# Hybrid attention layer with compressed keys and a gated feed-forward block

A Trainium2 kernel in Tile, and a series of changes to it. Each change is traced through the code, then its result is given.

The kernel keeps activations transposed and splits most fp32 matmul operands into a high and a low float32r part, so that three TensorE products stand for one. `PLAN` lays out the attention phase step by step: projections, score and softmax passes, and the compressed branch, with results mixed into `mixh` and `mixl`. The output projection fills `h1t` through transposes, and the feed-forward block then runs 22 units, each as seven half-size products over three PSUM banks, before the down projection and the final norm. ScalarE, VectorE and GpSimd share copies and elementwise work, and loads are issued from the sync queue. Order comes from tracked reads and writes of tiles and from pool slots, which tiles of one tag take in code order.

## The kernel

This version passes the check below.

~~~python
import math
from contextlib import ExitStack
import numpy as np
import concourse.bass as bass
import concourse.tile as tile
from concourse import mybir
from concourse.masks import make_identity
from concourse._compat import with_exitstack
F32 = mybir.dt.float32
F32R = mybir.dt.float32r
AF = mybir.ActivationFunctionType
ALU = mybir.AluOpType
P = 128
S = 512
D = 1024
NT = S // P
KT = D // P
DH = 64
NA = 8
NBH = 8
NPAIR = 4
NCMP = 32
CSTRIDE = 16
FFN = 2816
NJ = FFN // P
EPS = 1e-6
BIG = 1e30
TW = 640
WC = 512
RB = 32
LAST = 4
DELAY = 3
ORDER = [('a', 0), ('a', 1), ('b', 0), ('a', 2), ('b', 1), ('b', 2), ('a', 3), ('b', 3)]
BANKS = {"S": 2, "PT": 3, "O": 1, "proj": 2}
BUFS = {"w_raw": 3, "w_hl": 5, "pf": 2, "P": 2, "T": 2, "mf": 1, "oc": 1, "g": 2, "h1": 4, "pair": 1, "raw2": 4, "hl2": 2, "xe": 2, "xf": 1, "q": 6, "y": 2}
ENG = {"0": "apav", "ob": "ap", "s": "vvvp", "w": "avap", "m": "vp", "o0": "av", "b0": "vpvp", "v0": "vv", "r0":
    "avav", "c0": "vp", "o1": "vv", "q1": "vpap", "k1": "apvp", "b1": "vpap", "v1": "av", "r1": "apap", "c1": "ap",
    "o2": "vv", "q2": "apap", "k2": "vvap", "b2": "vvap", "o3": "ap", "q3": "avvv", "k3": "vpav", "b3": "vpav", "o4":
    "vp", "o5": "ap", "o6": "vp", "o7": "vp", "gu": "avav", "h": "vav",
    "d": "av", "t": "aavavaaa", "c": "v"}
MISC = {"qh": "a", "ql": "v", "kh": "a", "kl": "v", "mh": "a", "ml": "p", "rl": "v", "l0": "v", "l1": "v", "l2":
    "v", "l3": "v", "tr": "v", "tq": "v", "tk": "v", "tb": "v", "ts": "p", "tw": "v", "fh": "v", "oa": "v"}
PLAN = ("r0 b0 A00 r1 A01 c0 q1 k1 s c1 A10 w A11 v1 q2 v0 m B00s C0 B00w B01s k2 B01w b1 A20 A21 C1 b2 B10s "
        "B10w B11s o2 B11w b3 C2 B20s o1 B20w o6 B21s k3 q3 o4 B21w o3 A30 A31 C3 o7 o5 B30s o0 B30w B31s "
        "B31w")
@with_exitstack
def tile_hybrid_layer(ctx: ExitStack, tc: tile.TileContext, xT, w_qk0, w_t, w_av, w_vb, w_o, w_gu, w_d,
                      rel, pos2, cw1, cb1, cw2, gT, gf_row, oh, cmask, out):
    nc = tc.nc
    PS = bass.MemoryType.PSUM
    const = ctx.enter_context(tc.tile_pool(name="const", bufs=1))
    act = ctx.enter_context(tc.tile_pool(name="act", bufs=1))
    ws = ctx.enter_context(tc.tile_pool(name="ws", bufs=2))
    psum = ctx.enter_context(tc.tile_pool(name="psum", bufs=2, space=PS))
    dram = ctx.enter_context(tc.tile_pool(name="dram", bufs=1, space=bass.MemoryType.DRAM))
    def bank(tag):
        return psum.tile([P, 512], F32, name=tag, bufs=BANKS[tag])
    engines = {"a": nc.scalar, "v": nc.vector, "p": nc.gpsimd}
    def copy(e, out, in_):
        if e == "a":
            nc.scalar.copy(out, in_)
        else:
            engines[e].tensor_copy(out, in_)
    def tt(e, out, in0, in1, op):
        engines[e].tensor_tensor(out=out, in0=in0, in1=in1, op=op)
    def split(src, n, hi, lo):
        raw = ws.tile([P, WC], F32, name="w_raw", bufs=BUFS["w_raw"])
        nc.sync.dma_start(raw[:, :n], src)
        w = ws.tile([P, 2, WC], F32R, name="w_hl", bufs=BUFS["w_hl"])
        copy(hi, w[:, 0, :n], raw[:, :n])
        engines[lo].tensor_tensor(out=w[:, 1, :n], in0=raw[:, :n], in1=w[:, 0, :n].bitcast(F32), op=ALU.subtract)
        return w
    def mm3(ps, w, sl, xh, xl, first, last, skip=False):
        nc.tensor.matmul(ps, w[:, 0, sl], xh, start=first, stop=False, skip_group_check=skip)
        nc.tensor.matmul(ps, w[:, 0, sl], xl, start=False, stop=False, skip_group_check=skip)
        nc.tensor.matmul(ps, w[:, 1, sl], xh, start=False, stop=last, skip_group_check=skip)
    def mm3x(ps, xh, xl, w, sl, first, last):
        nc.tensor.matmul(ps, xh, w[:, 0, sl], start=first, stop=False)
        nc.tensor.matmul(ps, xh, w[:, 1, sl], start=False, stop=False)
        nc.tensor.matmul(ps, xl, w[:, 0, sl], start=False, stop=last)
    ident = const.tile([P, P], F32, name="ident")
    make_identity(nc, ident)
    ones = const.tile([P, P], F32, name="ones")
    nc.vector.memset(ones, 1.0)
    ii = const.tile([P, 64], F32, name="ii")
    nc.vector.tensor_tensor(out=ii, in0=ident[:, 0:64], in1=ident[:, 64:128], op=ALU.add)
    g_sb = const.tile([P, 2, KT], F32, name="g_sb")
    nc.sync.dma_start(g_sb, gT.rearrange("p (a k) -> p a k", a=2))
    cb_sb = const.tile([P, 2], F32, name="cb_sb")
    cw2_sb = const.tile([P, 3, DH], F32, name="cw2_sb")
    pos_sb = const.tile([P, 2, CSTRIDE], F32, name="pos_sb")
    cm_sb = const.tile([P, NT, NCMP], F32, name="cm_sb")
    rstd_t = const.tile([P, NT], F32, name="rstd_t")
    nrstd_t = const.tile([P, NT], F32, name="nrstd_t")
    gates = const.tile([P, NT, 24], F32, name="gates")
    nv = const.tile([P, NT], F32, name="nv")
    nt = const.tile([P, NT], F32, name="nt")
    def rsqrt_rows(parts, dst, pt):
        for t in range(NT):
            for n, a in enumerate(parts):
                nc.tensor.matmul(pt[:, t:t + 1], a[:, t * P:(t + 1) * P], ones[:, 0:1], start=n == 0,
                                 stop=n == len(parts) - 1)
        nc.vector.tensor_scalar(nv, pt[:, :NT], 1.0 / D, EPS, op0=ALU.mult, op1=ALU.add)
        nc.scalar.activation(nt, nv, AF.Sqrt)
        nc.vector.reciprocal(dst, nt)
        nc.vector.tensor_tensor(out=nt, in0=dst, in1=dst, op=ALU.mult)
        nc.vector.tensor_tensor(out=nt, in0=nt, in1=nv, op=ALU.mult)
        nc.vector.tensor_scalar(nt, nt, -0.5, 1.5, op0=ALU.mult, op1=ALU.add)
        nc.vector.tensor_tensor(out=dst, in0=dst, in1=nt, op=ALU.mult)
    def spread(rt, diag, ps):
        nc.vector.tensor_tensor(out=diag.rearrange("p (t c) -> p t c", t=NT),
                                in0=ident[:, None, :].to_broadcast([P, NT, P]),
                                in1=rt[:, :, None].to_broadcast([P, NT, P]), op=ALU.mult)
        nc.tensor.matmul(ps, ones, diag, start=True, stop=True)
        return ps
    ph1 = ExitStack()
    at = ph1.enter_context(tc.tile_pool(name="attn", bufs=2))
    rel_sb = const.tile([33, 16], F32, name="rel_sb")
    nc.sync.dma_start(rel_sb[0:32], rel)
    nc.vector.memset(rel_sb[32:33], 1.0)
    oh_sb = at.tile([33, 2, TW], F32, name="PTh")
    nc.sync.dma_start(oh_sb, oh.rearrange("b (a v) -> b a v", a=2))
    gd = dram.tile([16, RB, TW], F32, name="gd")
    gs = at.tile([16, 2, TW], F32, name="PTl")
    g1 = dram.tile([16, TW], F32, name="gh")
    warm = bank("S")
    for _ in range(12):
        nc.tensor.matmul(warm[:, :P], ones, ones, start=True, stop=True)
    for a in range(2):
        for c in range(2):
            pg = bank("proj")
            nc.tensor.matmul(pg[:16, :TW // 2], rel_sb, oh_sb[:, a, c * TW // 2:(c + 1) * TW // 2],
                             start=True, stop=True)
            nc.vector.tensor_copy(gs[:, a, c * TW // 2:(c + 1) * TW // 2], pg[:16, :TW // 2])
    nc.sync.dma_start(g1[0:8], gs[0:8, 0])
    nc.sync.dma_start(g1[8:16], gs[8:16, 1])
    xh = at.tile([P, KT, S], F32R, name="xh", bufs=1)
    xl = at.tile([P, KT, S], F32R, name="xl", bufs=1)
    acc = at.tile([P, S], F32, name="oc", bufs=BUFS["oc"])
    va = at.tile([P, NT, NA, P], F32R, name="va", bufs=1)
    vb = at.tile([P, NT, 4, P], F32R, name="vb", bufs=1)
    stat, ps_q, ps_k = bank("PT"), bank("PT"), bank("PT")
    ps_v = [bank("O"), bank("proj"), bank("proj"), bank("S")]
    wv = {}
    R1 = at.tile([P, S], F32, name="R1", bufs=1)
    def load(kt):
        xr = at.tile([P, S], F32, name="Qb", bufs=2)
        nc.sync.dma_start(xr, xT[kt * P:(kt + 1) * P, :])
        nc.scalar.activation(xh[:, kt], xr, AF.Copy, scale=g_sb[:, 0, kt:kt + 1])
        nc.vector.scalar_tensor_tensor(out=xl[:, kt], in0=xr, scalar=g_sb[:, 0, kt:kt + 1],
                                       in1=xh[:, kt].bitcast(F32), op0=ALU.mult, op1=ALU.subtract)
        wv[kt] = split(w_qk0[kt], 256, *ENG["0"][:2]), split(w_av[kt], 512, *ENG["0"][2:])
        if kt == 0:
            nc.scalar.activation(acc, xr, AF.Square)
        else:
            sq = at.tile([P, S], F32, name="PTh")
            nc.scalar.activation(sq, xr, AF.Square)
            nc.gpsimd.tensor_tensor(out=acc, in0=acc, in1=sq, op=ALU.add)
    def project_0(kt):
        for n, ps in enumerate((ps_q, ps_k)):
            mm3(ps, wv[kt][0], slice(n * P, (n + 1) * P), xh[:, kt], xl[:, kt], kt == 0, kt == KT - 1)
        for t in range(NT):
            tk = slice(t * P, (t + 1) * P)
            mm3x(ps_v[t], xh[:, kt, tk], xl[:, kt, tk], wv[kt][1], slice(0, 512), kt == 0, kt == KT - 1)
    for kt in range(KT):
        load(kt)
        if kt > 1:
            project_0(kt - 2)
    rsqrt_rows([acc], rstd_t, stat)
    nc.vector.tensor_scalar(nrstd_t, rstd_t, -1.0, None, op0=ALU.mult)
    diag = at.tile([P, S], F32, name="PTl")
    spread(rstd_t, diag, stat)
    nc.scalar.copy(R1, stat)
    project_0(KT - 2)
    project_0(KT - 1)
    def lay_bias(h):
        nc.sync.dma_start(gd[h:h + 1], g1[h:h + 1][:, None, :].to_broadcast([1, RB, TW]))
    def bias_table(h):
        t = at.tile([P, S], F32, name="T", bufs=BUFS["T"])
        for r in range(0, P, RB):
            ap = bass.AP(tensor=gd.tensor, offset=gd.offset + h * RB * TW + 127 - r, ap=[[TW - 1, RB], [1, S]])
            nc.sync.dma_start(t[r:r + RB], ap)
        return t
    def proj_t(i, tok):
        ps = bank("proj")
        for c in range(2):
            w = split(w_t[i, :, c * 512:(c + 1) * 512], 512, *ENG[tok][2 * c:2 * c + 2])
            for k in range(4):
                kt = 4 * c + k
                mm3(ps, w, slice(k * P, (k + 1) * P), xh[:, kt], xl[:, kt], kt == 0, kt == KT - 1)
        return ps
    def scaled(ps, scale, e="v"):
        f = at.tile([P, S], F32, name="pf", bufs=BUFS["pf"])
        if e == "v":
            nc.vector.scalar_tensor_tensor(out=f, in0=ps, scalar=scale, in1=R1, op0=ALU.mult, op1=ALU.mult)
        else:
            nc.scalar.activation(f, ps, AF.Copy, scale=scale)
            tt(e, f, f, R1, ALU.mult)
        return f
    def split_pair(f, hi, lo):
        n = at.tile([P, 2, S], F32R, name="pair", bufs=BUFS["pair"])
        copy(hi, n[:, 0], f)
        tt(lo, n[:, 1], f, n[:, 0].bitcast(F32), ALU.subtract)
        return n
    def place(dst, row, slot, n, s, part):
        nc.sync.dma_start(dst[row:row + 64, slot].bitcast(F32), n[64 * s:64 * s + 64, part].bitcast(F32))
    def make_q(ps, tag, bufs=1, e="v"):
        f = scaled(ps, -0.125, e)
        q = at.tile([P, 2, S], F32R, name=tag, bufs=bufs)
        n = split_pair(f, MISC["qh"], MISC["ql"])
        for s in range(2):
            place(q, 64 * s, s, n, s, 0)
            place(q, 64 - 64 * s, s, n, s, 1)
        return q
    KL = [at.tile([P, 2, S], F32R, name="KL%d" % n, bufs=1) for n in range(3)]
    for kl in KL:
        nc.gpsimd.memset(kl[64:128, 0].bitcast(F32), 0.0)
        nc.gpsimd.memset(kl[0:64, 1].bitcast(F32), 0.0)
    def make_k(ps, tag, which, bufs=1, e="v"):
        f = scaled(ps, 1.0, e)
        kd = at.tile([P, 2, S], F32R, name="KD" + tag, bufs=bufs)
        kl = KL[which]
        n = split_pair(f, MISC["kh"], MISC["kl"])
        for s in range(2):
            for row in (0, 64):
                place(kd, row, s, n, s, 0)
            place(kl, 64 * s, s, n, s, 1)
        return kd, kl
    def make_v(dst, ps, t):
        n = dst.shape[1]
        src = ps[:, :n * DH].rearrange("p (h d) -> p h d", d=DH)
        nc.scalar.activation(dst[:, :, 0:DH], src, AF.Copy, scale=rstd_t[:, t:t + 1])
        nc.vector.scalar_tensor_tensor(out=dst[:, :, DH:P], in0=src, scalar=rstd_t[:, t:t + 1],
                                       in1=dst[:, :, 0:DH].bitcast(F32), op0=ALU.mult, op1=ALU.subtract)
    def make_vb(t, ps):
        make_v(vb[:, t], ps, t)
        nc.scalar.activation(gates[:, t], ps[:, 256:280], AF.Exp, scale=nrstd_t[:, t:t + 1])
        nc.vector.tensor_scalar(gates[:, t], gates[:, t], 1.0, None, op0=ALU.add)
    def project_vb(ts, tok):
        tiles = [bank("proj") for _ in ts]
        for kt in range(KT):
            w = split(w_vb[kt], 280, *ENG[tok][:2])
            for t, ps in zip(ts, tiles):
                tk = slice(t * P, (t + 1) * P)
                mm3x(ps[:, :280], xh[:, kt, tk], xl[:, kt, tk], w, slice(0, 280), kt == 0, kt == KT - 1)
        for t, ps in zip(ts, tiles):
            make_vb(t, ps)
    mix2 = [[act.tile([P, KT // 2, S], F32R, name="act%d%d" % (x, c)) for c in range(2)] for x in range(2)]
    mixh, mixl = [[m[ft // 4][:, ft % 4] for ft in range(KT)] for m in mix2]
    PO = [0, 128, 384, 768]
    def attend(q, s, kd, kl, ks, T, v, o, gate, first, last):
        den = at.tile([P, NT], F32, name="den", bufs=4)
        mn = at.tile([P, NT], F32, name="mn", bufs=4)
        p = at.tile([P, 1280], F32, name="P", bufs=BUFS["P"])
        for group in ((3,), (2, 0), (1,)):
            sc = bank("S")
            for t in group:
                w = (t + 1) * P
                tk = slice(t * P, (t + 1) * P)
                sv = sc[:, S - w:] if t else sc[:, :w]
                nc.tensor.matmul(sv, q[:, s, tk], kd[:, ks, :w], start=True, stop=False)
                nc.tensor.matmul(sv, q[:, s, tk], kl[:, ks, :w], start=False, stop=True)
            for t in group:
                w = (t + 1) * P
                pp = p[:, PO[t]:PO[t] + w]
                sv = sc[:, S - w:] if t else sc[:, :w]
                nc.vector.tensor_tensor_reduce(out=pp, in0=sv, in1=T[:, S - w:], op0=ALU.add, op1=ALU.min,
                                               scale=1.0, scalar=3e38, accum_out=mn[:, t:t + 1])
                nc.scalar.activation(pp, pp, AF.Exp, bias=mn[:, t:t + 1], scale=-1.0, accum_out=den[:, t:t + 1])
        if gate is not None:
            nc.vector.scalar_tensor_tensor(out=den, in0=den, scalar=1e-30, in1=gates[:, :, gate], op0=ALU.max,
                                           op1=ALU.mult)
        nc.vector.reciprocal(den, den)
        ph = at.tile([P, 1664], F32R, name="PTh")
        pl = at.tile([P, 1664], F32R, name="PTl")
        for group in ((3,), (2, 0), (1,)):
            pt = bank("PT")
            for t in group:
                w = (t + 1) * P
                pp = p[:, PO[t]:PO[t] + w]
                nc.gpsimd.tensor_scalar(pp, pp, den[:, t:t + 1], 1.0, op0=ALU.mult, op1=ALU.mult)
                pv = pt[:, S - w:] if t else pt[:, :w]
                for kb in range(t + 1):
                    nc.tensor.transpose(pv[:, kb * P:(kb + 1) * P], pp[:, kb * P:(kb + 1) * P], ident)
            for t in group:
                w = (t + 1) * P
                pv = (pt[:, S - w:] if t else pt[:, :w]).rearrange("p (b c) -> p b c", c=P)
                ov = [bass.AP(tensor=x.tensor, offset=x.offset + P * t, ap=[x.ap[0], [384, t + 1], [1, P]])
                      for x in (ph, pl)]
                if MISC["l%d" % t] == "p":
                    pp = p[:, PO[t]:PO[t] + w].rearrange("p (b c) -> p b c", c=P)
                    nc.scalar.copy(pp, pv)
                    pv = pp
                nc.scalar.copy(ov[0], pv)
                tt(MISC["l%d" % t], ov[1], pv, ov[0].bitcast(F32), ALU.subtract)
        for x, kb in ((0, 0), (0, 3), (1, 0), (1, 3), (0, 1), (1, 1), (1, 2), (0, 2)):
            c0 = kb * 384 + kb * P
            n = S - kb * P
            if x == 0:
                nc.tensor.matmul(o[:, kb * P:], v(kb), ph[:, c0:c0 + n], start=first and kb == 0,
                                 stop=last and kb == 2)
            else:
                nc.tensor.matmul(o[:, kb * P:], v(kb), pl[:, c0:c0 + n], start=False, stop=False)
    def finish_head(o, s, c, mf):
        hs = slice(64 * s, 64 * s + 64)
        nc.scalar.copy(c[hs], o[64:128])
        if MISC["fh"] == "v":
            nc.vector.tensor_tensor(out=mf[hs], in0=o[0:64], in1=c[hs], op=ALU.add)
        else:
            nc.scalar.copy(mf[hs], o[0:64])
            tt(MISC["fh"], mf[hs], mf[hs], c[hs], ALU.add)
    def finish_pair(mf, ft):
        copy(MISC["mh"], mixh[ft], mf)
        engines[MISC["ml"]].tensor_tensor(out=mixl[ft], in0=mf, in1=mixh[ft].bitcast(F32), op=ALU.subtract)
    cu = at.tile([P, 2, 64], F32, name="cu", bufs=1)
    def blocks(i, wi, tok):
        f = scaled(proj_t(i, tok), 1.0, MISC["tr"])
        r = at.tile([P, 2, S], F32, name="Qb", bufs=2)
        nb = S - CSTRIDE
        for g in range(2):
            gp = slice(64 * g, 64 * g + 64)
            nc.gpsimd.memset(r[64:128, g, nb:], 0.0)
            for h, n in ((0, S), (1, nb)):
                hp = slice(64 * h, 64 * h + 64)
                nc.vector.tensor_tensor(out=r[hp, g, :n].rearrange("p (n l) -> p n l", l=CSTRIDE),
                                        in0=f[gp, S - n:].rearrange("p (n l) -> p n l", l=CSTRIDE), op=ALU.add,
                                        in1=pos_sb[gp, None, h].to_broadcast([64, n // CSTRIDE, CSTRIDE]))
        rhl = mix2[wi][1].rearrange("p (x g) s -> p x g s", x=2)
        nc.scalar.copy(rhl[:, 0], r)
        tt(MISC["rl"], rhl[:, 1], r, rhl[:, 0].bitcast(F32), ALU.subtract)
        return rhl
    def compress(rhl, wi, tok):
        ps = bank("proj")
        for c in range(4):
            w = split(cw1[wi, :, c * 512:(c + 1) * 512], 512, *ENG[tok][:2])
            for k in range(4):
                l = 4 * c + k
                nc.tensor.matmul(ps[:, :256].rearrange("p (a h) -> p a h", a=2),
                                 rhl.rearrange("p x g (n l) -> p (x g) n l", l=CSTRIDE)[:, :, :, l],
                                 w[:, :, k * P:(k + 1) * P], start=l == 0, stop=l == CSTRIDE - 1)
        t = at.tile([P, P], F32, name="ct", bufs=4)
        t2 = at.tile([P, P], F32, name="ct", bufs=4)
        nc.scalar.copy(t, ps[:, 128:256])
        nc.vector.tensor_tensor(out=t2, in0=ps[:, 0:128], in1=t, op=ALU.add)
        return t2
    u2 = at.tile([P, 2, 2, 2, NCMP], F32, name="u2", bufs=1)
    nc.gpsimd.memset(u2, 0.0)
    def compress_mlp(t2):
        u = cu
        t = at.tile([P, 2, 64], F32, name="ct", bufs=4)
        for wi in range(2):
            pu = bank("S")
            nc.tensor.matmul(pu[:, :64], t2[wi], ii, start=True, stop=True)
            nc.vector.tensor_scalar(u[:, wi], pu[:, :64], cb_sb[:, wi:wi + 1], None, op0=ALU.add)
        nc.vector.tensor_tensor(out=t, in0=u, in1=u, op=ALU.mult)
        nc.vector.tensor_scalar(t, t, 0.044715, 1.0, op0=ALU.mult, op1=ALU.add)
        nc.vector.tensor_tensor(out=t, in0=t, in1=u, op=ALU.mult)
        nc.scalar.activation(t, t, AF.Tanh, scale=math.sqrt(2.0 / math.pi))
        nc.vector.tensor_scalar(t, t, 1.0, 0.5, op0=ALU.add, op1=ALU.mult)
        nc.vector.tensor_tensor(out=u, in0=u, in1=t, op=ALU.mult)
        pk = bank("S")
        nc.tensor.matmul(pk[:, :64], cw2_sb[:, 0:2].rearrange("p a d -> p (a d)"), u[:, 0], start=True, stop=True)
        kc = at.tile([P, 2, 2, NCMP], F32R, name="kc", bufs=1)
        pkv = pk[:, :64].rearrange("p (g n) -> p g n", g=2)
        nc.scalar.copy(kc[:, :, 0], pkv)
        nc.vector.tensor_tensor(out=kc[:, :, 1], in0=pkv, in1=kc[:, :, 0].bitcast(F32), op=ALU.subtract)
        for g in range(2):
            nc.vector.tensor_copy(u2[:, g, :, g], u[:, 1, None, 32 * g:32 * g + 32].to_broadcast([P, 2, NCMP]))
        pv = bank("S")
        for g in range(2):
            nc.tensor.matmul(pv[:, g * DH:(g + 1) * DH], u2[:, g].rearrange("p x h n -> p (x h n)"), cw2_sb[:, 2],
                             start=True, stop=True)
        vc = at.tile([P, 2, P], F32R, name="vc", bufs=1)
        pvv = pv[:, :P].rearrange("p (g d) -> p g d", g=2)
        nc.scalar.copy(vc[:, :, 0:64], pvv)
        nc.vector.tensor_tensor(out=vc[:, :, 64:128], in0=pvv, in1=vc[:, :, 0:64].bitcast(F32), op=ALU.subtract)
        return kc, vc
    def cmp_probs(q, i, kc):
        sc = bank("S")
        sv = sc.rearrange("p (t s x n) -> p t s x n", t=NT, s=2, x=2)
        for t in range(NT):
            for s in range(2):
                nc.tensor.matmul(sv[:, t, s], q[:, s, t * P:(t + 1) * P], kc[:, s], start=True, stop=True)
        y = at.tile([P, NT, 2, NCMP], F32, name="cy")
        mn = at.tile([P, NT, 2], F32, name="cmn")
        den = at.tile([P, NT, 2], F32, name="cden")
        nc.vector.tensor_tensor(out=y, in0=sv[:, :, :, 0], in1=cm_sb[:, :, None, :].to_broadcast([P, NT, 2, NCMP]),
                                op=ALU.add)
        nc.vector.tensor_tensor(out=y, in0=sv[:, :, :, 1], in1=y, op=ALU.add)
        nc.vector.tensor_reduce(out=mn, in_=y, axis=mybir.AxisListType.X, op=ALU.min)
        nc.vector.tensor_scalar(mn, mn, 1e20, None, op0=ALU.min)
        yb = y.rearrange("p t s n -> p (t s) n")
        nc.gpsimd.tensor_tensor(out=yb, in0=yb, in1=mn.rearrange("p t s -> p (t s)")[:, :, None]
                                .to_broadcast([P, 2 * NT, NCMP]), op=ALU.subtract)
        nc.scalar.activation(y, y, AF.Exp, scale=-1.0)
        nc.vector.tensor_reduce(out=den, in_=y, axis=mybir.AxisListType.X, op=ALU.add)
        for s in range(2):
            nc.vector.scalar_tensor_tensor(out=den[:, :, s], in0=den[:, :, s], scalar=1e-30,
                                           in1=gates[:, :, 3 * (4 * s + i)], op0=ALU.max, op1=ALU.mult)
        nc.vector.reciprocal(den, den)
        nc.gpsimd.tensor_tensor(out=yb, in0=yb, in1=den.rearrange("p t s -> p (t s)")[:, :, None]
                                .to_broadcast([P, 2 * NT, NCMP]), op=ALU.mult)
        pt = bank("PT")
        for t in range(NT):
            nc.tensor.transpose(pt[:64, t * P:(t + 1) * P], y[:, t].rearrange("p s n -> p (s n)"), ident)
        c = at.tile([P, S], F32R, name="cp", bufs=1)
        nc.scalar.copy(c[0:64], pt[:64])
        nc.vector.tensor_tensor(out=c[64:128], in0=pt[:64], in1=c[0:64].bitcast(F32), op=ALU.subtract)
        return c
    hp = dram.tile([D, S], F32, name="hp")
    def out_a(f, tok):
        w = split(w_o[f, :, 0:512], 512, *ENG[tok][:2])
        ps = bank("proj")
        for ft in range(4):
            mm3(ps, w, slice(ft * P, (ft + 1) * P), mixh[ft], mixl[ft], ft == 0, ft == 3)
        xr = at.tile([P, S], F32, name="pf", bufs=BUFS["pf"])
        nc.sync.dma_start(xr, xT[f * P:(f + 1) * P, :])
        if MISC["oa"] == "v":
            nc.vector.tensor_tensor(out=xr, in0=ps, in1=xr, op=ALU.add)
        else:
            y = at.tile([P, S], F32, name="pf", bufs=BUFS["pf"])
            nc.scalar.copy(y, ps)
            tt(MISC["oa"], xr, xr, y, ALU.add)
        nc.sync.dma_start(hp[f * P:(f + 1) * P, :], xr)
    heads = [h for c, i in ORDER for h in ((2 * i, 2 * i + 1) if c == "a" else (NA + i, NA + 4 + i))]
    nc.sync.dma_start(cb_sb, cb1)
    nc.sync.dma_start(cw2_sb, cw2.rearrange("p (a d) -> p a d", a=3))
    nc.sync.dma_start(pos_sb, pos2.rearrange("p (h l) -> p h l", h=2))
    nc.sync.dma_start(cm_sb, cmask.rearrange("p (t n) -> p t n", t=NT))
    for h in heads:
        lay_bias(h)
    made = {}
    def pair_tiles(m):
        if ("mf", m) not in made:
            made["mf", m] = at.tile([P, S], F32, name="mf", bufs=BUFS["mf"]), at.tile([P, S], F32, name="oc", bufs=BUFS["oc"])
        return made["mf", m]
    def head_done(o, s, m):
        mf, c = pair_tiles(m)
        finish_head(o, s, c, mf)
        if s == 1:
            finish_pair(mf, m)
    def mix_a(i, s):
        o = bank("O")
        h = 2 * i + s
        attend(made["q", i], s, *made["k", i], s, bias_table(h), lambda kb: va[:, kb, h], o, None, True, True)
        head_done(o, s, ORDER.index(("a", i)))
    def mix_b(i, s, win):
        h = 4 * s + i
        q = made["b", i]
        if not win:
            made["T"], made["o"] = bias_table(NA + h), bank("O")
        T, o = made["T"], made["o"]
        if not win:
            attend(q, s, *made["ksl"], s, T, lambda kb: vb[:, kb, s], o, 3 * h + 1, True, False)
        else:
            attend(q, s, *made["kw"], s, T, lambda kb: vb[:, kb, 2 + s], o, 3 * h + 2, False, False)
            nc.tensor.matmul(o, made["mlp"][1][:, s], made["cmp", i], start=False, stop=True)
            head_done(o, s, ORDER.index(("b", i)))
    for t in range(NT):
        make_v(va[:, t], ps_v[t], t)
    made["q", 0], made["k", 0] = make_q(ps_q, "Qa"), make_k(ps_k, "a", 0)
    for step in PLAN.split():
        n, i = step[0], step[1:]
        if n == "A":
            mix_a(int(i[0]), int(i[1]))
        elif n == "B":
            mix_b(int(i[0]), int(i[1]), i[2] == "w")
        elif n == "C":
            made["cmp", int(i)] = cmp_probs(made["b", int(i)], int(i), made["mlp"][0])
        elif n == "q":
            made["q", int(i)] = make_q(proj_t(2 * int(i) - 2, step), "Qa", e=MISC["tq"])
        elif n == "k":
            made["k", int(i)] = make_k(proj_t(2 * int(i) - 1, step), "a", 0, e=MISC["tk"])
        elif n == "b":
            made["b", int(i)] = make_q(proj_t(10 + int(i), step), "Qb", 2, MISC["tb"])
        elif n == "s":
            made["ksl"] = make_k(proj_t(8, step), "b", 1, 2, MISC["ts"])
        elif n == "w":
            made["kw"] = make_k(proj_t(9, step), "b", 2, 2, MISC["tw"])
        elif n == "v":
            project_vb((2 * int(i), 2 * int(i) + 1), step)
        elif n == "r":
            made["r" + i] = blocks(6 + int(i), int(i), step)
        elif n == "c":
            made["c" + i] = compress(made["r" + i], int(i), step)
        elif n == "m":
            made["mlp"] = compress_mlp((made["c0"], made["c1"]))
        elif n == "o":
            out_a(int(i), step)
    ph1.close()
    ff = ctx.enter_context(tc.tile_pool(name="ff", bufs=2))
    HD = D // 2
    HS = S // 2
    HK = KT // 2
    def raw2():
        return ff.tile([P, 2, WC], F32, name="raw2", bufs=BUFS["raw2"])
    def split2(raw, hi, lo, w=None):
        if w is None:
            w = ff.tile([P, 2, 2, WC], F32R, name="hl2", bufs=BUFS["hl2"])
        copy(hi, w[:, 0], raw)
        tt(lo, w[:, 1], raw, w[:, 0].bitcast(F32), ALU.subtract)
        return w
    def raw1():
        return ws.tile([P, WC], F32, name="w_raw", bufs=BUFS["w_raw"])
    def split1(raw, hi, lo):
        w = ws.tile([P, 2, WC], F32R, name="w_hl", bufs=BUFS["w_hl"])
        copy(hi, w[:, 0], raw)
        tt(lo, w[:, 1], raw, w[:, 0].bitcast(F32), ALU.subtract)
        return w
    X1 = [ff.tile([P, HK, 2, HS], F32R, name="X1%d" % i, bufs=1) for i in range(2)]
    X2 = [ff.tile([P, HK, 5, HS], F32R, name="X2%d" % i, bufs=1) for i in range(2)]
    h1t = ff.tile([P, NT, D], F32, name="h1t", bufs=1)
    h1d = dram.tile([NT, P, D], F32, name="h1d")
    h1s = {}
    ng = ff.tile([P, KT], F32, name="ng", bufs=1)
    nc.vector.tensor_scalar(ng, g_sb[:, 1], -1.0, None, op0=ALU.mult)
    def turn(f):
        pt = bank("PT")
        for t in range(NT):
            nc.tensor.transpose(pt[:, t * P:(t + 1) * P], h1s[f][:, t * P:(t + 1) * P], ident)
        copy(ENG["t"][f], h1t[:, :, f * P:(f + 1) * P], pt.rearrange("p (t c) -> p t c", t=NT))
    def lower(k):
        e = ff.tile([P, 3, HS], F32, name="xe", bufs=BUFS["xe"])
        nc.scalar.activation(e[:, 0:3:2], h1s[k].rearrange("p (a n) -> p a n", a=2), AF.Copy, scale=ng[:, k:k + 1])
        tt("v", e[:, 1], e[:, 0], e[:, 2], ALU.subtract)
        copy("a", X1[0][:, k], e[:, 0:2])
        tt("v", X1[1][:, k], e[:, 0:2], X1[0][:, k].bitcast(F32), ALU.subtract)
        return e
    def upper(k, e):
        f = ff.tile([P, 5, HS], F32, name="xf", bufs=BUFS["xf"])
        nc.scalar.activation(f[:, 0:2], h1s[HK + k].rearrange("p (a n) -> p a n", a=2), AF.Copy,
                             scale=ng[:, HK + k:HK + k + 1])
        nc.vector.scalar_tensor_tensor(out=f[:, 2], in0=f[:, 1], scalar=-1.0, in1=e[:, 1], op0=ALU.mult,
                                       op1=ALU.subtract)
        tt("v", f[:, 3], f[:, 1], e[:, 2], ALU.subtract)
        nc.vector.scalar_tensor_tensor(out=f[:, 4], in0=f[:, 0], scalar=-1.0, in1=f[:, 2], op0=ALU.mult,
                                       op1=ALU.subtract)
        copy("p", X2[0][:, k], f)
        tt("v", X2[1][:, k], f, X2[0][:, k].bitcast(F32), ALU.subtract)
    last = []
    for k in range(HK):
        for n, f in enumerate((k, HK + k)):
            w = split(w_o[f, :, 512:1024], 512, *ENG["ob"])
            xr = ff.tile([P, S], F32, name="g", bufs=BUFS["g"])
            nc.sync.dma_start(xr, hp[f * P:(f + 1) * P, :])
            ps = bank(("proj", "S")[f % 2])
            for ft in range(4, KT):
                mm3(ps, w, slice((ft - 4) * P, (ft - 3) * P), mixh[ft], mixl[ft], ft == 4, ft == KT - 1)
            h1 = ff.tile([P, S], F32, name="h1", bufs=BUFS["h1"])
            h1s[f] = h1
            nc.vector.tensor_tensor(out=h1, in0=ps, in1=xr, op=ALU.add)
            if n == 0:
                e = lower(k)
            else:
                upper(k, e)
            last.append(f)
            if len(last) > DELAY:
                turn(last[len(last) - 1 - DELAY])
    for f in last[KT - DELAY:]:
        turn(f)
    ss = ff.tile([P, NT, 2], F32, name="ss", bufs=1)
    def square(t, c, x):
        junk = ff.tile([P, HD], F32, name="g", bufs=BUFS["g"])
        nc.scalar.activation(junk, x, AF.Square, scale=1.0 / 64, accum_out=ss[:, t, c:c + 1])
    def rsqrt(t, out):
        v, w, r = nv[:, t:t + 1], nt[:, t:t + 1], out[:, t:t + 1]
        nc.vector.tensor_scalar(v, ss[:, t, 1:2], ss[:, t, 0:1], EPS / 4, op0=ALU.add, op1=ALU.add)
        nc.scalar.activation(w, v, AF.Sqrt)
        nc.vector.reciprocal(r, w)
        nc.vector.tensor_scalar(w, r, v, w, op0=ALU.mult, op1=ALU.add)
        nc.vector.reciprocal(r, w)
    R2 = ff.tile([P, S], F32, name="R2", bufs=1)
    def second_norm():
        for t in range(NT):
            for c in range(2):
                square(t, c, h1t[:, t, c * HD:(c + 1) * HD])
        for t in range(NT):
            rsqrt(t, nrstd_t)
        stat = bank("O")
        diag = ff.tile([P, S], F32, name="g", bufs=BUFS["g"])
        spread(nrstd_t, diag, stat)
        nc.scalar.copy(R2, stat)
        for t in range(NT):
            nc.sync.dma_start(h1d[t], h1t[:, t])
    def weights(j):
        l0, l1, l2, c, d = raw2(), raw2(), raw2(), raw1(), raw1()
        nc.sync.dma_start(l0[:, 0], w_gu[j, 0, :, 0:WC])
        nc.sync.dma_start(c, w_gu[j, 1, :, 0:WC])
        nc.sync.dma_start(d, w_gu[j, 1, :, WC:])
        nc.sync.dma_start(l1[:, 1], w_gu[j, 0, :, WC:])
        tt("v", l0[:, 1], c, d, ALU.add)
        w0 = split2(l0, "a", "v")
        tt("v", l1[:, 0], l0[:, 1], l0[:, 0], ALU.add)
        w1 = split2(l1, "a", "v")
        tt("v", l2[:, 0], l1[:, 0], l1[:, 1], ALU.add)
        tt("v", l2[:, 1], c, l0[:, 0], ALU.add)
        return {"a": w0[:, :, 0], "S1": w0[:, :, 1], "S2": w1[:, :, 0], "b": w1[:, :, 1],
                "S4": split1(l2[:, 0], "a", "v"), "S3": split1(l2[:, 1], "a", "v"), "d": split1(d, "a", "v")}
    def product(ps, w, X, b, first):
        for k in range(HK):
            mm3(ps, w, slice(k * P, (k + 1) * P), X[0][:, k, b], X[1][:, k, b], first and k == 0, k == HK - 1, True)
    quads = ["act00", "act01", "act10", "act11"]
    zs = [q[:, i] for tag in quads for q in [act.tile([P, 4, S], F32, name=tag)] for i in range(4)]
    Z = ff.tile([P, KT, S], F32, name="h1t", bufs=1)
    zs += [Z[:, i] for i in range(NJ - 16)]
    def quarter():
        return ff.tile([P, HS], F32, name="q", bufs=BUFS["q"])
    def first_part(j):
        u = {"w": weights(j), "A": bank("S")[:, :HS], "B": bank("PT")[:, :HS], "C": bank("proj")[:, :HS],
             "y": ff.tile([P, S], F32, name="y", bufs=BUFS["y"]), "q1": quarter(), "p5": quarter(), "u2": quarter()}
        product(u["A"], u["w"]["a"], X1, 0, True)
        nc.scalar.copy(u["q1"], u["A"])
        product(u["C"], u["w"]["S1"], X1, 1, True)
        nc.scalar.copy(u["p5"], u["C"])
        return u
    def second_part(j, u):
        y, z = u["y"], zs[j]
        product(u["A"], u["w"]["S2"], X2, 2, False)
        nc.scalar.copy(u["u2"], u["A"])
        product(u["B"], u["w"]["b"], X2, 0, True)
        tt("v", y[:, :HS], u["B"], u["q1"], ALU.add)
        product(u["C"], u["w"]["S4"], X2, 1, False)
        tt("v", y[:, HS:], u["C"], u["u2"], ALU.add)
        tt("v", y, y, R2, ALU.mult)
        nc.scalar.activation(y, y, AF.Silu, scale=-1.0)
        product(u["A"], u["w"]["S3"], X2, 3, False)
        tt("v", z[:, HS:], u["A"], u["p5"], ALU.add)
    def third_part(j, u):
        y, z = u["y"], zs[j]
        product(u["A"], u["w"]["d"], X2, 4, False)
        tt("v", z[:, :HS], u["A"], y[:, :HS], ALU.mult)
        tt("v", z[:, HS:], z[:, HS:], y[:, HS:], ALU.mult)
    units = {0: first_part(0), 1: first_part(1)}
    second_norm()
    second_part(0, units[0])
    third_part(0, units[0])
    for j in range(1, NJ):
        if j > 1:
            units[j] = first_part(j)
            third_part(j - 1, units[j - 1])
        second_part(j, units[j])
    third_part(NJ - 1, units[NJ - 1])
    GT = [ff.tile([P, n, S], F32R, name=tag, bufs=1) for n, tag in ((4, "X10"), (4, "X11"), (10, "X20"), (10, "X21"))]
    GH = [GT[0][:, k] for k in range(4)] + [GT[2][:, k] for k in range(10)] + [GT[3][:, k] for k in range(8)]
    GL = [GT[1][:, k] for k in range(4)]
    def w_down(k, w=None):
        raw = raw2()
        nc.sync.dma_start(raw, w_d[k * P:(k + 1) * P, :].rearrange("p (a n) -> p a n", a=2))
        return split2(raw, *ENG["d"], w)
    def split_g(k):
        if k % 4 == 0 and k:
            q = act.tile([P, 4, S], F32R, name=quads[k // 4 - 1]) if k < 20 else GT[3][:, 8:]
            GL.extend(q[:, i] for i in range(min(4, NJ - k)))
        copy("a", GH[k], zs[k])
        tt("v", GL[k], zs[k], GH[k].bitcast(F32), ALU.subtract)
    def down(ps, t, c, k, w):
        tk = slice(t * P, (t + 1) * P)
        mm3x(ps[c][t], GH[k][:, tk], GL[k][:, tk], w[:, :, c], slice(0, HD), k == 0, k == NJ - 1)
    ps = [[bank(n) for n in ("S", "S", "proj", "proj")], [bank(n) for n in ("PT", "PT", "PT", "O")]]
    def h1_back(t):
        if t % 2 == 0:
            h1r.append(ff.tile([P, 2, D], F32, name=("X10", "X11")[t // 2], bufs=1))
        nc.sync.dma_start(h1r[t // 2][:, t % 2], h1d[t])
    def cell(t, c):
        return h1r[t // 2][:, t % 2, c * HD:(c + 1) * HD]
    h1r, gf, ws_last = [], [], []
    for k in range(NJ):
        if k < NJ - LAST:
            w = w_down(k)
        elif k < NJ - 2:
            ws_last.append(w_down(k))
        else:
            if k == NJ - 2:
                wx = ff.tile([P, 2, 2, 2, WC], F32R, name="X20", bufs=1)
            ws_last.append(w_down(k, wx[:, k - NJ + 2]))
        split_g(k)
        if k < NJ - LAST:
            for c in range(2):
                for t in range(NT):
                    down(ps, t, c, k, w)
        if k in (1, 2):
            gf.append(ff.tile([P, HD], F32, name="y", bufs=BUFS["y"]))
            nc.sync.dma_start(gf[-1], gf_row[:, (k - 1) * HD:k * HD].to_broadcast([P, HD]))
        if k in (7, 9, 11, 13):
            h1_back((k - 7) // 2)
    for t in range(NT):
        for c in range(2):
            for i, k in enumerate(range(NJ - LAST, NJ)):
                down(ps, t, c, k, ws_last[i])
            x = cell(t, c)
            nc.vector.scalar_tensor_tensor(out=x, in0=ps[c][t], scalar=nrstd_t[:, t:t + 1], in1=x, op0=ALU.mult,
                                           op1=ALU.add)
            square(t, c, x)
            if c == 0:
                tt(ENG["c"], x, x, gf[0], ALU.mult)
        rsqrt(t, rstd_t)
        r = rstd_t[:, t:t + 1]
        y = ff.tile([P, HD], F32, name="h1", bufs=BUFS["h1"])
        nc.vector.scalar_tensor_tensor(out=y, in0=cell(t, 1), scalar=r, in1=gf[1], op0=ALU.mult, op1=ALU.mult)
        nc.sync.dma_start(out[t * P:(t + 1) * P, HD:], y)
        x = cell(t, 0)
        nc.scalar.activation(x, x, AF.Copy, scale=r)
        nc.scalar.dma_start(out[t * P:(t + 1) * P, :HD], x)
def _bucket(dist):
    d = np.maximum(dist, 1).astype(np.float32)
    large = 16 + (np.log(d / np.float32(16)) / np.float32(math.log(128.0)) * np.float32(16)).astype(np.int32)
    return np.where(dist < 16, dist, np.minimum(large, 31))
def _constants():
    delta = 511 - np.arange(TW)
    ok = (delta >= 0) & (delta < S)
    b = _bucket(np.clip(delta, 0, S))
    mult = (delta <= 128).astype(np.int32) + (delta % 4 == 0) + (delta % 16 == 0)
    oh = np.zeros((33, 2, TW), np.float32)
    for a in range(2):
        live = ok & (mult > 0) if a == 0 else ok
        oh[b[live], a, np.nonzero(live)[0]] = -1.0
        oh[32, a] = np.where(live, -np.log(np.maximum(mult, 1)).astype(np.float32) if a == 0 else np.float32(0), BIG)
    q = np.arange(P)[:, None, None] + P * np.arange(NT)[None, :, None]
    n = np.arange(NCMP)[None, None, :]
    cm = np.where(CSTRIDE * n + 31 <= q, 0.0, BIG).astype(np.float32)
    return oh.reshape(33, 2 * TW), cm.reshape(P, NT * NCMP)
def _cols(w, idx):
    k = w.shape[0]
    return np.ascontiguousarray(w[:, idx].reshape(k // P, P, len(idx)).transpose(1, 0, 2)).reshape(P, -1)
def kernel(**inputs):
    import concourse.bacc as _bacc
    from concourse.bass_utils import run_bass_kernel_spmd as _run
    i = {k: np.asarray(v) for k, v in inputs.items()}
    wi = i["w_in"][0]
    r = np.arange
    pairs_b = [np.concatenate([r(64) + 64 * p, r(64) + 64 * (p + 4)]) for p in range(4)]
    t_cols = []
    for p in range(1, 4):
        t_cols += [128 * p + r(128), 512 + 128 * p + r(128)]
    t_cols += [2048 + r(128), 2176 + r(128), 2304 + r(128), 2560 + r(128)]
    t_cols += [1536 + pb for pb in pairs_b]
    w_t = np.stack([_cols(wi, c) for c in t_cols])
    w_qk0 = wi[:, np.concatenate([r(128), 512 + r(128)])].reshape(KT, P, 256)
    w_av = wi[:, 1024:1536].reshape(KT, P, 512)
    w_vb = wi[:, np.concatenate([2432 + r(128), 2688 + r(128), 2816 + r(24)])].reshape(KT, P, 280)
    ra, rb = [128 * p + r(128) for p in range(4)], [512 + pb for pb in pairs_b]
    rows = np.concatenate([(ra if c == "a" else rb)[p] for c, p in ORDER])
    wo = i["w_out"][0][rows]
    w_o = np.stack([_cols(wo, 128 * f + r(128)) for f in range(KT)])
    w_gu = np.stack([np.stack([_cols(i[n][0], 128 * j + r(128)) for n in ("w_gate", "w_up")]) for j in range(NJ)])
    def w1(w):
        return w[0].reshape(2, 16, 64, P).transpose(0, 2, 1, 3).reshape(P, 2048)
    oh, cm = _constants()
    arrays = {
        "xT": i["x"][0].T, "w_qk0": w_qk0, "w_t": w_t, "w_av": w_av, "w_vb": w_vb, "w_o": w_o, "w_gu": w_gu, "w_d": i["w_down"][0],
        "rel": i["rel_bias"],
        "pos2": np.tile(i["cmp_pos"][0].reshape(2, 16, 64).transpose(2, 0, 1).reshape(64, 32), (2, 1)),
        "cw1": np.stack([w1(i["cmp_k_w1"]), w1(i["cmp_v_w1"])]),
        "cb1": np.stack([i["cmp_k_b1"][0], i["cmp_v_b1"][0]], axis=1),
        "cw2": np.concatenate([i["cmp_k_w2"][0], i["cmp_k_w2"][0], i["cmp_v_w2"][0]], axis=1),
        "gT": np.concatenate([i[n].reshape(KT, P).T for n in ("norm1_g", "norm2_g")], axis=1),
        "gf": i["norm_f_g"].reshape(1, D),
        "oh": oh, "cmask": cm,
    }
    arrays = {f"in_{k}_dram": np.ascontiguousarray(v) for k, v in arrays.items()}
    nc = _bacc.Bacc("TRN2", target_bir_lowering=False, num_devices=1, dynamic_dma_scratch_size=4096)
    args = [nc.dram_tensor(k, v.shape, mybir.dt.from_np(v.dtype), kind="ExternalInput").ap()
            for k, v in arrays.items()]
    args.append(nc.dram_tensor("out_0_dram", (S, D), F32, kind="ExternalOutput").ap())
    with tile.TileContext(nc, schedule_with_timeline_sim=True) as tc:
        tile_hybrid_layer(tc, *args)
    res = _run(nc, [arrays], core_ids=[0])
    return np.ascontiguousarray(res.results[0]["out_0_dram"])[None]
~~~

## The check

Each version is built for the chip and then run in the instruction-level simulator with its race detector on. The run must end, and the outputs must be finite and agree with the reference within bounds. A version can fail by a data race (a PSUM bank conflict among them), a semaphore race, a deadlock, NaN or inf, wrong values, a read of memory that it has not written, or a refusal by the build. The simulator fills memory that was never written with NaN and refuses most reads of bytes that still belong to an earlier tile. Tile gives a tile its slot at its first write; tiles of one tag take their slots in the order in which the code first writes them, while other ready work may be reordered; a deadlock over slots is found when the kernel is built.

## Change 1, to the kernel above

~~~diff
--- before.py
+++ after.py
@@ -614,6 +614,9 @@
         nc.scalar.copy(u["p5"], u["C"])
         return u
     def second_part(j, u):
+        if j == 16:
+            Z = ff.tile([P, KT, S], F32, name="h1t", bufs=1)
+            zs.extend(Z[:, i] for i in range(NJ - 16))
         y, z = u["y"], zs[j]
         product(u["A"], u["w"]["S2"], X2, 2, False)
         nc.scalar.copy(u["u2"], u["A"])
@@ -621,10 +624,10 @@
         tt("v", y[:, :HS], u["B"], u["q1"], ALU.add)
         product(u["C"], u["w"]["S4"], X2, 1, False)
         tt("v", y[:, HS:], u["C"], u["u2"], ALU.add)
+        product(u["A"], u["w"]["S3"], X2, 3, False)
+        tt("v", z[:, HS:], u["A"], u["p5"], ALU.add)
         tt("v", y, y, R2, ALU.mult)
         nc.scalar.activation(y, y, AF.Silu, scale=-1.0)
-        product(u["A"], u["w"]["S3"], X2, 3, False)
-        tt("v", z[:, HS:], u["A"], u["p5"], ALU.add)
     def third_part(j, u):
         y, z = u["y"], zs[j]
         product(u["A"], u["w"]["d"], X2, 4, False)
~~~

The change creates a third `h1t` tile inside `second_part` at `j == 16`, appends its slices to `zs`, and moves the `S3` product and its add ahead of the `R2` multiply and Silu. Two things are to be checked: whether `zs[16]` to `zs[21]` name the same written storage in `second_part`, `third_part` and `split_g`, and whether `u["u2"]` is copied from `u["A"]` before the `S3` product accumulates there.

`NJ` is 2816 / 128 = 22, so `zs` is built with 16 slices of the `act` tiles and `NJ - 16` = 6 slices of `Z` before any `second_part` runs. The added `zs.extend` appends six entries at indices 22 to 27. `second_part`, `third_part` and `split_g` index `zs` with at most 21, so `zs[16]` to `zs[21]` stay slices of the first `Z` in all three. The inner `Z` is a local name whose tile is never written, so it never takes the single `h1t` slot.

`nc.scalar.copy(u["u2"], u["A"])` still stands directly after the `S2` product. The `S3` matmuls write the bytes which that copy reads, so the tracked write-after-read holds them until the copy is done. All have `start=False`, and the Trainium skill, page "PSUM — Partial Sum Buffer", states that such a matmul adds where the bit is set. The delayed multiply and Silu touch only `y` and `R2`, which the `S3` product and its add never use, and `third_part` still follows both.

Verdict: it passes the check.

Result: the version passed the check.

## Change 2, to the kernel above

~~~diff
--- before.py
+++ after.py
@@ -679,7 +679,7 @@
                 for t in range(NT):
                     down(ps, t, c, k, w)
         if k in (1, 2):
-            gf.append(ff.tile([P, HD], F32, name="y", bufs=BUFS["y"]))
+            gf.append(ff.tile([P, HD], F32, name="g", bufs=BUFS["g"]))
             nc.sync.dma_start(gf[-1], gf_row[:, (k - 1) * HD:k * HD].to_broadcast([P, HD]))
         if k in (7, 9, 11, 13):
             h1_back((k - 7) // 2)
~~~

The change allocates the two `gf` tiles under tag `g`, which has two slots, instead of tag `y`. Two things are to be checked: whether the `diag` and `junk` tiles of `second_norm` have released their `g` slots by the time the `gf` loads need them, and whether every `junk` tile of `square` in the final loop can obtain a `g` slot while `gf[0]` and `gf[1]` are in use.

`second_norm` writes eight `junk` tiles and then `diag` under tag `g`. No instruction reads a `junk` tile, so each slot is free after its own Square activation, and `diag` is last read by the matmul in `spread`. The `gf` loads stand at `k` 1 and 2 of the down loop, where no other `g` tile is live. They take both slots of `"g": 2`.

`gf[0]` is read at `c == 0` of every `t`, and `gf[1]` by the `y` multiply of every `t`, so each is held through `t` 3. The first `square` of the final loop is `square(0, 0, x)`, whose `junk` is a third tile for two slots.

To free `gf[0]`, its multiply at `t` 3 must run. That multiply overwrites the `x` that `square(3, 0, x)` reads, so it follows that square. To free `gf[1]`, `rsqrt(3, rstd_t)` must run, which reads `ss` from the same square. The `junk` of `t` 3 is written after the `junk` of `t` 0 in tag order. The first square therefore waits for slots that only later squares can free, and the build cannot order it.

Verdict: it deadlocks.

Result: the version deadlocked.

~~~text
DeadlockException: Deadlock detected!
Tile g_7122 (needed by I-7123, InstActivation from kernel.py::564) is waiting for a slot of tag 'g' (without tag= or offset=, a tile's tag is its name) of pool 'ff' (bufs=2); all of that tag's slots are held by g_6572, g_6605.
If the tiles on a line above must be live at the same time, raise bufs= for their tag or give some of them another tag.
  line 765, in kernel: with tile.TileContext(nc, schedule_with_timeline_sim=True) as tc:
~~~

## Change 3, to the kernel above

This one passes the check and is taken as given; later changes start from it.

~~~diff
--- before.py
+++ after.py
@@ -37,7 +37,7 @@
     "avav", "c0": "vp", "o1": "vv", "q1": "vpap", "k1": "apvp", "b1": "vpap", "v1": "av", "r1": "apap", "c1": "ap",
     "o2": "vv", "q2": "apap", "k2": "vvap", "b2": "vvap", "o3": "ap", "q3": "avvv", "k3": "vpav", "b3": "vpav", "o4":
     "vp", "o5": "ap", "o6": "vp", "o7": "vp", "gu": "avav", "h": "vav",
-    "d": "av", "t": "aavavaaa", "c": "v"}
+    "d": "av", "t": "aaaaaaaa", "c": "v"}
 MISC = {"qh": "a", "ql": "v", "kh": "a", "kl": "v", "mh": "a", "ml": "p", "rl": "v", "l0": "v", "l1": "v", "l2":
     "v", "l3": "v", "tr": "v", "tq": "v", "tk": "v", "tb": "v", "ts": "p", "tw": "v", "fh": "v", "oa": "v"}
 PLAN = ("r0 b0 A00 r1 A01 c0 q1 k1 s c1 A10 w A11 v1 q2 v0 m B00s C0 B00w B01s k2 B01w b1 A20 A21 C1 b2 B10s "
~~~

## Change 4, on top of change 3

~~~diff
--- before.py
+++ after.py
@@ -32,7 +32,7 @@
 DELAY = 3
 ORDER = [('a', 0), ('a', 1), ('b', 0), ('a', 2), ('b', 1), ('b', 2), ('a', 3), ('b', 3)]
 BANKS = {"S": 2, "PT": 3, "O": 1, "proj": 2}
-BUFS = {"w_raw": 3, "w_hl": 5, "pf": 2, "P": 2, "T": 2, "mf": 1, "oc": 1, "g": 2, "h1": 4, "pair": 1, "raw2": 4, "hl2": 2, "xe": 2, "xf": 1, "q": 6, "y": 2}
+BUFS = {"w_raw": 3, "w_hl": 5, "pf": 2, "P": 2, "T": 2, "mf": 1, "oc": 1, "g": 3, "h1": 4, "pair": 1, "raw2": 6, "hl2": 3, "xe": 4, "xf": 2}
 ENG = {"0": "apav", "ob": "ap", "s": "vvvp", "w": "avap", "m": "vp", "o0": "av", "b0": "vpvp", "v0": "vv", "r0":
     "avav", "c0": "vp", "o1": "vv", "q1": "vpap", "k1": "apvp", "b1": "vpap", "v1": "av", "r1": "apap", "c1": "ap",
     "o2": "vv", "q2": "apap", "k2": "vvap", "b2": "vvap", "o3": "ap", "q3": "avvv", "k3": "vpav", "b3": "vpav", "o4":
@@ -535,29 +535,18 @@
         tt("v", f[:, 3], f[:, 1], e[:, 2], ALU.subtract)
         nc.vector.scalar_tensor_tensor(out=f[:, 4], in0=f[:, 0], scalar=-1.0, in1=f[:, 2], op0=ALU.mult,
                                        op1=ALU.subtract)
-        copy("p", X2[0][:, k], f)
+        copy("a", X2[0][:, k], f)
         tt("v", X2[1][:, k], f, X2[0][:, k].bitcast(F32), ALU.subtract)
-    last = []
-    for k in range(HK):
-        for n, f in enumerate((k, HK + k)):
-            w = split(w_o[f, :, 512:1024], 512, *ENG["ob"])
-            xr = ff.tile([P, S], F32, name="g", bufs=BUFS["g"])
-            nc.sync.dma_start(xr, hp[f * P:(f + 1) * P, :])
-            ps = bank(("proj", "S")[f % 2])
-            for ft in range(4, KT):
-                mm3(ps, w, slice((ft - 4) * P, (ft - 3) * P), mixh[ft], mixl[ft], ft == 4, ft == KT - 1)
-            h1 = ff.tile([P, S], F32, name="h1", bufs=BUFS["h1"])
-            h1s[f] = h1
-            nc.vector.tensor_tensor(out=h1, in0=ps, in1=xr, op=ALU.add)
-            if n == 0:
-                e = lower(k)
-            else:
-                upper(k, e)
-            last.append(f)
-            if len(last) > DELAY:
-                turn(last[len(last) - 1 - DELAY])
-    for f in last[KT - DELAY:]:
-        turn(f)
+    def out_b(f):
+        xr = ff.tile([P, S], F32, name="g", bufs=BUFS["g"])
+        nc.sync.dma_start(xr, hp[f * P:(f + 1) * P, :])
+        w = split(w_o[f, :, 512:1024], 512, *ENG["ob"])
+        ps = bank(("proj", "S")[f % 2])
+        for ft in range(4, KT):
+            mm3(ps, w, slice((ft - 4) * P, (ft - 3) * P), mixh[ft], mixl[ft], ft == 4, ft == KT - 1)
+        h1 = ff.tile([P, S], F32, name="h1", bufs=BUFS["h1"])
+        h1s[f] = h1
+        nc.vector.tensor_tensor(out=h1, in0=ps, in1=xr, op=ALU.add)
     ss = ff.tile([P, NT, 2], F32, name="ss", bufs=1)
     def square(t, c, x):
         junk = ff.tile([P, HD], F32, name="g", bufs=BUFS["g"])
@@ -571,9 +560,6 @@
         nc.vector.reciprocal(r, w)
     R2 = ff.tile([P, S], F32, name="R2", bufs=1)
     def second_norm():
-        for t in range(NT):
-            for c in range(2):
-                square(t, c, h1t[:, t, c * HD:(c + 1) * HD])
         for t in range(NT):
             rsqrt(t, nrstd_t)
         stat = bank("O")
@@ -599,15 +585,10 @@
     def product(ps, w, X, b, first):
         for k in range(HK):
             mm3(ps, w, slice(k * P, (k + 1) * P), X[0][:, k, b], X[1][:, k, b], first and k == 0, k == HK - 1, True)
-    quads = ["act00", "act01", "act10", "act11"]
-    zs = [q[:, i] for tag in quads for q in [act.tile([P, 4, S], F32, name=tag)] for i in range(4)]
-    Z = ff.tile([P, KT, S], F32, name="h1t", bufs=1)
-    zs += [Z[:, i] for i in range(NJ - 16)]
-    def quarter():
-        return ff.tile([P, HS], F32, name="q", bufs=BUFS["q"])
-    def first_part(j):
-        u = {"w": weights(j), "A": bank("S")[:, :HS], "B": bank("PT")[:, :HS], "C": bank("proj")[:, :HS],
-             "y": ff.tile([P, S], F32, name="y", bufs=BUFS["y"]), "q1": quarter(), "p5": quarter(), "u2": quarter()}
+    def first_part(j, w=None):
+        q = ff.tile([P, 3, HS], F32, name="xe", bufs=BUFS["xe"])
+        u = {"w": w or weights(j), "A": bank("S")[:, :HS], "B": bank("PT")[:, :HS], "C": bank("proj")[:, :HS],
+             "y": ff.tile([P, S], F32, name="g", bufs=BUFS["g"]), "q1": q[:, 0], "p5": q[:, 1], "u2": q[:, 2]}
         product(u["A"], u["w"]["a"], X1, 0, True)
         nc.scalar.copy(u["q1"], u["A"])
         product(u["C"], u["w"]["S1"], X1, 1, True)
@@ -630,8 +611,30 @@
         product(u["A"], u["w"]["d"], X2, 4, False)
         tt("v", z[:, :HS], u["A"], y[:, :HS], ALU.mult)
         tt("v", z[:, HS:], z[:, HS:], y[:, HS:], ALU.mult)
-    units = {0: first_part(0), 1: first_part(1)}
+    es, ahead = [], {}
+    for f in range(KT):
+        out_b(f)
+        if f < HK:
+            es.append(lower(f))
+        else:
+            upper(f - HK, es[f - HK])
+        if f >= DELAY:
+            turn(f - DELAY)
+        if f == 2 or f == 5:
+            ahead[f // 3] = weights(f // 3)
+        if f == DELAY + 3:
+            for t in range(NT):
+                square(t, 0, h1t[:, t, :HD])
+    for f in range(KT - DELAY, KT):
+        turn(f)
+    for t in range(NT):
+        square(t, 1, h1t[:, t, HD:])
+    units = {j: first_part(j, ahead[j]) for j in range(2)}
     second_norm()
+    quads = ["act00", "act01", "act10", "act11"]
+    zs = [q[:, i] for tag in quads for q in [act.tile([P, 4, S], F32, name=tag)] for i in range(4)]
+    Z = ff.tile([P, KT, S], F32, name="h1t", bufs=1)
+    zs += [Z[:, i] for i in range(NJ - 16)]
     second_part(0, units[0])
     third_part(0, units[0])
     for j in range(1, NJ):
@@ -679,7 +682,7 @@
                 for t in range(NT):
                     down(ps, t, c, k, w)
         if k in (1, 2):
-            gf.append(ff.tile([P, HD], F32, name="y", bufs=BUFS["y"]))
+            gf.append(ff.tile([P, HD], F32, name="g", bufs=BUFS["g"]))
             nc.sync.dma_start(gf[-1], gf_row[:, (k - 1) * HD:k * HD].to_broadcast([P, HD]))
         if k in (7, 9, 11, 13):
             h1_back((k - 7) // 2)
~~~

The change reorders the output projection, prefetches `weights` for two units inside it, moves the `h1t` squares out of `second_norm`, and folds tags `y` and `q` into `g` and `xe`. Two things are to be checked: whether the five `w_hl` slots let every `out_b` proceed while both prefetched units hold theirs, and whether each `square` runs after the `turn` calls that fill its half of `h1t`.

`weights` writes three `w_hl` tiles, for `S4`, `S3` and `d`. Unit 0's three are read only in `second_part(0)` and `third_part(0)`, which leaves two of five slots. `out_b(3)` to `out_b(5)` pass through those two. Then `weights(1)` puts its `S4` and `S3` there, and its `d` is a sixth tile. In tag order the `w` of `out_b(6)` and `out_b(7)` stand behind that `d`.

`out_b(7)` needs its `w` before it can write its `S` bank. `first_part(0)` takes `A` from tag `S` behind that bank, and `second_part(0)` accumulates on that `A`. So unit 0 frees nothing, and the circle closes. Unit 1's second `hl2` tile, the fourth for three slots, waits for unit 0's `a` and `S1` products. Unit 1's raw `d` and two `out_b` inputs keep all three `w_raw` slots, which also stops the `c` load of `weights(2)`.

The first squares stand after `turn(3)` and read blocks 0 to 3, and the second after `turn(7)` read blocks 4 to 7. Their order holds, but the deadlock remains.

Verdict: it deadlocks.

Result: the version deadlocked.

~~~text
DeadlockException: Deadlock detected!
Tile hl2_3564 (needed by I-3565, InstTensorCopy from kernel.py::61) is waiting for a slot of tag 'hl2' (without tag= or offset=, a tile's tag is its name) of pool 'ff' (bufs=3); all of that tag's slots are held by hl2_3429, hl2_3433, hl2_3560.
Tile w_raw_3904 (needed by I-3907, InstDMACopy from kernel.py::574) is waiting for a slot of tag 'w_raw' (without tag= or offset=, a tile's tag is its name) of pool 'ws' (bufs=3); all of that tag's slots are held by w_raw_3554, w_raw_3580, w_raw_3623.
Tile w_hl_3575 (needed by I-3576, InstTensorCopy from kernel.py::61) is waiting for a slot of tag 'w_hl' (without tag= or offset=, a tile's tag is its name) of pool 'ws' (bufs=5); all of that tag's slots are held by w_hl_3438, w_hl_3441, w_hl_3444, w_hl_3569, w_hl_3572.
[cut]
~~~

## Change 5, on top of change 3

~~~diff
--- before.py
+++ after.py
@@ -32,7 +32,7 @@
 DELAY = 3
 ORDER = [('a', 0), ('a', 1), ('b', 0), ('a', 2), ('b', 1), ('b', 2), ('a', 3), ('b', 3)]
 BANKS = {"S": 2, "PT": 3, "O": 1, "proj": 2}
-BUFS = {"w_raw": 3, "w_hl": 5, "pf": 2, "P": 2, "T": 2, "mf": 1, "oc": 1, "g": 2, "h1": 4, "pair": 1, "raw2": 4, "hl2": 2, "xe": 2, "xf": 1, "q": 6, "y": 2}
+BUFS = {"w_raw": 3, "w_hl": 5, "pf": 2, "P": 2, "T": 2, "mf": 1, "oc": 1, "g": 3, "h1": 4, "pair": 1, "raw2": 6, "hl2": 3, "xe": 4, "xf": 2}
 ENG = {"0": "apav", "ob": "ap", "s": "vvvp", "w": "avap", "m": "vp", "o0": "av", "b0": "vpvp", "v0": "vv", "r0":
     "avav", "c0": "vp", "o1": "vv", "q1": "vpap", "k1": "apvp", "b1": "vpap", "v1": "av", "r1": "apap", "c1": "ap",
     "o2": "vv", "q2": "apap", "k2": "vvap", "b2": "vvap", "o3": "ap", "q3": "avvv", "k3": "vpav", "b3": "vpav", "o4":
@@ -535,29 +535,18 @@
         tt("v", f[:, 3], f[:, 1], e[:, 2], ALU.subtract)
         nc.vector.scalar_tensor_tensor(out=f[:, 4], in0=f[:, 0], scalar=-1.0, in1=f[:, 2], op0=ALU.mult,
                                        op1=ALU.subtract)
-        copy("p", X2[0][:, k], f)
+        copy("a", X2[0][:, k], f)
         tt("v", X2[1][:, k], f, X2[0][:, k].bitcast(F32), ALU.subtract)
-    last = []
-    for k in range(HK):
-        for n, f in enumerate((k, HK + k)):
-            w = split(w_o[f, :, 512:1024], 512, *ENG["ob"])
-            xr = ff.tile([P, S], F32, name="g", bufs=BUFS["g"])
-            nc.sync.dma_start(xr, hp[f * P:(f + 1) * P, :])
-            ps = bank(("proj", "S")[f % 2])
-            for ft in range(4, KT):
-                mm3(ps, w, slice((ft - 4) * P, (ft - 3) * P), mixh[ft], mixl[ft], ft == 4, ft == KT - 1)
-            h1 = ff.tile([P, S], F32, name="h1", bufs=BUFS["h1"])
-            h1s[f] = h1
-            nc.vector.tensor_tensor(out=h1, in0=ps, in1=xr, op=ALU.add)
-            if n == 0:
-                e = lower(k)
-            else:
-                upper(k, e)
-            last.append(f)
-            if len(last) > DELAY:
-                turn(last[len(last) - 1 - DELAY])
-    for f in last[KT - DELAY:]:
-        turn(f)
+    def out_b(f):
+        xr = ff.tile([P, S], F32, name="g", bufs=BUFS["g"])
+        nc.sync.dma_start(xr, hp[f * P:(f + 1) * P, :])
+        w = split(w_o[f, :, 512:1024], 512, *ENG["ob"])
+        ps = bank(("proj", "S")[f % 2])
+        for ft in range(4, KT):
+            mm3(ps, w, slice((ft - 4) * P, (ft - 3) * P), mixh[ft], mixl[ft], ft == 4, ft == KT - 1)
+        h1 = ff.tile([P, S], F32, name="h1", bufs=BUFS["h1"])
+        h1s[f] = h1
+        nc.vector.tensor_tensor(out=h1, in0=ps, in1=xr, op=ALU.add)
     ss = ff.tile([P, NT, 2], F32, name="ss", bufs=1)
     def square(t, c, x):
         junk = ff.tile([P, HD], F32, name="g", bufs=BUFS["g"])
@@ -599,15 +588,10 @@
     def product(ps, w, X, b, first):
         for k in range(HK):
             mm3(ps, w, slice(k * P, (k + 1) * P), X[0][:, k, b], X[1][:, k, b], first and k == 0, k == HK - 1, True)
-    quads = ["act00", "act01", "act10", "act11"]
-    zs = [q[:, i] for tag in quads for q in [act.tile([P, 4, S], F32, name=tag)] for i in range(4)]
-    Z = ff.tile([P, KT, S], F32, name="h1t", bufs=1)
-    zs += [Z[:, i] for i in range(NJ - 16)]
-    def quarter():
-        return ff.tile([P, HS], F32, name="q", bufs=BUFS["q"])
-    def first_part(j):
-        u = {"w": weights(j), "A": bank("S")[:, :HS], "B": bank("PT")[:, :HS], "C": bank("proj")[:, :HS],
-             "y": ff.tile([P, S], F32, name="y", bufs=BUFS["y"]), "q1": quarter(), "p5": quarter(), "u2": quarter()}
+    def first_part(j, w=None):
+        q = ff.tile([P, 3, HS], F32, name="xe", bufs=BUFS["xe"])
+        u = {"w": w or weights(j), "A": bank("S")[:, :HS], "B": bank("PT")[:, :HS], "C": bank("proj")[:, :HS],
+             "y": ff.tile([P, S], F32, name="g", bufs=BUFS["g"]), "q1": q[:, 0], "p5": q[:, 1], "u2": q[:, 2]}
         product(u["A"], u["w"]["a"], X1, 0, True)
         nc.scalar.copy(u["q1"], u["A"])
         product(u["C"], u["w"]["S1"], X1, 1, True)
@@ -630,8 +614,30 @@
         product(u["A"], u["w"]["d"], X2, 4, False)
         tt("v", z[:, :HS], u["A"], y[:, :HS], ALU.mult)
         tt("v", z[:, HS:], z[:, HS:], y[:, HS:], ALU.mult)
-    units = {0: first_part(0), 1: first_part(1)}
+    es, ahead = [], {}
+    for f in range(KT):
+        out_b(f)
+        if f < HK:
+            es.append(lower(f))
+        else:
+            upper(f - HK, es[f - HK])
+        if f >= DELAY:
+            turn(f - DELAY)
+        if f == 2 or f == 5:
+            ahead[f // 3] = weights(f // 3)
+        if f == DELAY + 3:
+            for t in range(NT):
+                square(t, 0, h1t[:, t, :HD])
+    for f in range(KT - DELAY, KT):
+        turn(f)
+    for t in range(NT):
+        square(t, 1, h1t[:, t, HD:])
+    units = {j: first_part(j, ahead[j]) for j in range(2)}
     second_norm()
+    quads = ["act00", "act01", "act10", "act11"]
+    zs = [q[:, i] for tag in quads for q in [act.tile([P, 4, S], F32, name=tag)] for i in range(4)]
+    Z = ff.tile([P, KT, S], F32, name="h1t", bufs=1)
+    zs += [Z[:, i] for i in range(NJ - 16)]
     second_part(0, units[0])
     third_part(0, units[0])
     for j in range(1, NJ):
@@ -679,7 +685,7 @@
                 for t in range(NT):
                     down(ps, t, c, k, w)
         if k in (1, 2):
-            gf.append(ff.tile([P, HD], F32, name="y", bufs=BUFS["y"]))
+            gf.append(ff.tile([P, HD], F32, name="g", bufs=BUFS["g"]))
             nc.sync.dma_start(gf[-1], gf_row[:, (k - 1) * HD:k * HD].to_broadcast([P, HD]))
         if k in (7, 9, 11, 13):
             h1_back((k - 7) // 2)
~~~

The change reorders the output projection, prefetches `weights` for two units inside it, adds earlier `h1t` squares while keeping those in `second_norm`, and folds tags `y` and `q` into `g` and `xe`. Two things are to be checked: whether `ss` holds each half's sum exactly once when `rsqrt` reads it, and whether the five `w_hl` slots let every `out_b` proceed while both prefetched units hold theirs.

`square` writes `ss[:, t, c:c + 1]` through `accum_out`, and no line clears `ss` first. An output that added to its cell would begin from unwritten memory, and the final loop writes the same cells again before `rsqrt(t, rstd_t)`. The output therefore replaces its cell. `second_norm` repeats all eight squares on an `h1t` that nothing changes after `turn(7)`, so `rsqrt` finds each sum once.

`weights(0)` stands after `out_b(2)` and `weights(1)` after `out_b(5)`, and each needs three `w_hl` tiles: six for five slots. Unit 1's `S4` and `S3` take the last two, its `d` waits, and `out_b(6)` and `out_b(7)` queue behind it. Their raw inputs and that raw `d` fill the three `w_raw` slots, so `c` of `weights(2)` waits as well.

Unit 0's `w_hl` tiles are freed by `second_part(0)` and `third_part(0)`, after `first_part(0)`. Its `A` follows the `S` bank of `out_b(7)` in tag order, and that bank needs the queued `w`. Unit 1's second `hl2` tile, a fourth for three slots, waits on `first_part(0)` too. No member of the circle can move.

Verdict: it deadlocks.

Result: the version deadlocked.

~~~text
DeadlockException: Deadlock detected!
Tile hl2_3564 (needed by I-3565, InstTensorCopy from kernel.py::61) is waiting for a slot of tag 'hl2' (without tag= or offset=, a tile's tag is its name) of pool 'ff' (bufs=3); all of that tag's slots are held by hl2_3429, hl2_3433, hl2_3560.
Tile w_raw_3920 (needed by I-3923, InstDMACopy from kernel.py::577) is waiting for a slot of tag 'w_raw' (without tag= or offset=, a tile's tag is its name) of pool 'ws' (bufs=3); all of that tag's slots are held by w_raw_3554, w_raw_3580, w_raw_3623.
Tile w_hl_3575 (needed by I-3576, InstTensorCopy from kernel.py::61) is waiting for a slot of tag 'w_hl' (without tag= or offset=, a tile's tag is its name) of pool 'ws' (bufs=5); all of that tag's slots are held by w_hl_3438, w_hl_3441, w_hl_3444, w_hl_3569, w_hl_3572.
[cut]
~~~
